# A change to a kernel

A Trainium2 kernel in Tile. Each change is traced through the code before it is run; then its result is given, and at the end why.

## The inputs

From the reference program:

~~~python
D_MODEL = 1024
BATCH = 1
SEQ = 256
DEPTH = 1
DEC_BATCH = 1
DEC_SEQ = 1024
PAST_LEN = 256
GRID_W = 64
HEAD_DIM = 64
GROUP_W = D_MODEL // 4
MIX_W = 4 * GROUP_W
LRU_W = GROUP_W
LRU_BLOCKS = 4
CONV_W = 4
LRU_C = 8.0
GQA_HEADS = GROUP_W // HEAD_DIM
GQA_KV = GQA_HEADS // 2
NAT_HEADS = GROUP_W // HEAD_DIM
NAT_WR = 8
NAT_WC = 16
RET_HEADS = GROUP_W // HEAD_DIM
RET_CHUNK = 128
D_FF = 11 * D_MODEL // 4
Q_BLOCK = 128
ROPE_BASE = 10000.0
EPS = 1e-6
NEG_INF = -1e30
N_MOD = 9
COL_WIDTHS = (LRU_W, LRU_W,
              GQA_HEADS * HEAD_DIM, GQA_KV * HEAD_DIM, GQA_KV * HEAD_DIM,
              GROUP_W, GROUP_W, GROUP_W,
              GROUP_W, GROUP_W, GROUP_W, GROUP_W)
IN_COLS = 2 * LRU_W + (GQA_HEADS + 2 * GQA_KV) * HEAD_DIM + 3 * GROUP_W + 4 * GROUP_W
kernel_name = 'hybrid_diffusion_prefix_trunk_step'
f32 = jnp.float32
_first_inputs = setup_inputs
_narrow_inputs = setup_inputs
~~~

The reference program's inputs, by name, type and shape:

~~~text
x_prompt: float32 [1, 256, 1024]
x_sample: float32 [1, 1024, 1024]
cache_b_k: float32 [1, 1, 256, 2, 64]
cache_b_v: float32 [1, 1, 256, 2, 64]
cache_c_k: float32 [1, 1, 256, 4, 64]
cache_c_v: float32 [1, 1, 256, 4, 64]
state_lru: float32 [1, 1, 2, 256]
state_ret: float32 [1, 1, 2, 4, 64, 64]
c: float32 [1, 1024]
c_ctx: float32 [1024]
w_mod: float32 [1, 1024, 9216]
b_mod: float32 [1, 9216]
norm_g: float32 [1, 3, 1024]
ffn_w_in: float32 [1, 2, 1024, 5632]
ffn_w_out: float32 [1, 2, 2816, 1024]
w_in: float32 [1, 1024, 2816]
w_out: float32 [1, 1024, 1024]
conv_w: float32 [1, 4, 256]
conv_b: float32 [1, 256]
lru_w_r: float32 [1, 2, 4, 64, 64]
lru_b_r: float32 [1, 2, 256]
lru_w_i: float32 [1, 2, 4, 64, 64]
lru_b_i: float32 [1, 2, 256]
lru_lambda: float32 [1, 2, 256]
gqa_qn: float32 [1, 64]
gqa_kn: float32 [1, 64]
nat_qn: float32 [1, 64]
nat_kn: float32 [1, 64]
nat_bias: float32 [1, 4, 15, 31]
ret_decay: float32 [1, 2, 4]
ret_gn: float32 [1, 256]
~~~

## The kernel

This version passes the check below. Parts that the changes do not touch are left out, as marked.

~~~python
from contextlib import ExitStack
import numpy as np
import concourse.bass as bass
import concourse.tile as tile
from concourse import mybir
from concourse._compat import with_exitstack
F32 = mybir.dt.float32
F32R = mybir.dt.float32r
AF = mybir.ActivationFunctionType
ALU = mybir.AluOpType
AX = mybir.AxisListType
PSUM = bass.MemoryType.PSUM
DRAM = bass.MemoryType.DRAM
P = 128
D = 1024
KT = 8
NLAT = 1024
NCTX = 256
T = NLAT + NCTX
FF = 2816
NFF = FF // P
EPS = 1e-6
CHUNKS = [(0, 512), (512, 512), (1024, 256)]
W5 = 1288
CO = NLAT + 3
KR0 = [0, 0, 0, 2, 4, 6, 8, 8]
SM_FIELDS = [
    ("norm_g", 24), ("bmod", 72), ("conv_w", 8), ("conv_b", 2), ("b_r", 4), ("b_i", 4),
    ("lam", 4), ("decay", 8), ("st_lru", 4), ("gn", 2), ("pos", 4),
]
SM = {}
_o = 0
for _n, _w in SM_FIELDS:
    SM[_n] = (_o, _w)
    _o += _w
NSM = _o
def tok_chunk(t):
    return (t // 4, (t % 4) * P)
@with_exitstack
def trunk_kernel(ctx: ExitStack, tc: tile.TileContext, I: dict, O: dict):
    nc = tc.nc
    V, S, G, TE = nc.vector, nc.scalar, nc.gpsimd, nc.tensor
    def pool(**kw):
        return ctx.enter_context(tc.tile_pool(**kw))
    cp = pool(name="cp", bufs=1)
    hp = pool(name="hp", bufs=1)
    m2 = pool(name="m2", bufs=5)
    rp = pool(name="rp", bufs=2)
    dp = pool(name="dp", bufs=1, space=DRAM)
    def opened(**kw):
        cm = tc.tile_pool(**kw)
        return cm, cm.__enter__()
    def closed(cm):
        cm.__exit__(None, None, None)
    wp_cm, wp = opened(name="wp", bufs=1, side="right")
    wm_cm, wm = opened(name="wm", bufs=2, side="right")
    t5_cm, t5 = opened(name="t5", bufs=12)
    def T5(dt=F32, name="t5t"):
        return t5.tile([P, W5], dt, name=name, tag="t5")
    def M2(dt=F32, name="m2t"):
        return m2.tile([P, 512], dt, name=name, tag="m2")
    ident = cp.tile([P, P], F32, name="ident")
    identr = cp.tile([P, P], F32R, name="identr")
    ones = cp.tile([P, P], F32, name="ones")
    small = cp.tile([P, NSM], F32, name="small")
    eps = cp.tile([P, 1], F32, name="eps")
    cs32 = cp.tile([P, KT, 32], F32, name="cs32")
    modT = cp.tile([P, 9, KT, 2], F32, name="modT")
    scl = cp.tile([P, 3, KT, 2], F32, name="scl")
    def smv(name, i=0, n=1):
        o, w = SM[name]
        return small[:, o + i:o + i + n]
    def load_split(src, n=1024):
        raw = wp.tile([P, 1024], F32, name="raw", tag="raw", bufs=2)
        hi = wp.tile([P, 1024], F32R, name="whi", tag="whi", bufs=4)
        lo = wp.tile([P, 1024], F32R, name="wlo", tag="wlo", bufs=4)
        with tc.high_priority():
            nc.sync.dma_start(raw[:, :n], src)
            S.copy(hi[:, :n], raw[:, :n])
            V.tensor_tensor(lo[:, :n], raw[:, :n], hi[:, :n].bitcast(F32), ALU.subtract)
        return hi, lo
    def split(hi, lo, src):
        S.copy(hi, src)
        V.tensor_tensor(lo, src, hi.bitcast(F32), ALU.subtract)
    x = [None] * KT
    nc.sync.dma_start(small, I["small"])
    cv = M2(name="cv")
    nc.sync.dma_start(cv[:, :16], I["cvec"])
    for d in range(KT):
        x[d] = T5(name=f"x{d}")
    for c, (t0, n) in enumerate(CHUNKS[:1]):
        for d in range(KT):
            nc.sync.dma_start(x[d][:, t0:t0 + n], I["xT"][:, d, t0:t0 + n])
    nc.sync.dma_start(ident, I["ident"])
    V.tensor_copy(identr, ident)
    V.memset(ones, 1.0)
    V.memset(eps, EPS)
    V.memset(cs32, 0.0)
    S.activation(cs32[:, :, 0:2], cv[:, :16].rearrange("p (k v) -> p k v", v=2), AF.Silu)
    psA = tc.tile_pool(name="psA", bufs=1, space=PSUM)
    pA = psA.__enter__()
    def PG(name="pg"):
        return pA.tile([P, 512], F32, name=name, tag="g", bufs=4)
    def PT_(dt=F32, name="ptb"):
        return pA.tile([P, 512], dt, name=name, tag="t", bufs=4)
    def mod_section(s):
        ps = PT_(name="mps")
        for k in range(KT):
            w = wm.tile([P, 1024], F32, name="wmt", tag="wmt")
            nc.sync.dma_start(w, I["wmod"][s, k])
            for c in range(4):
                TE.matmul(ps[32 * c:32 * c + 32, 0:256], cs32[:, k, :], w[:, c * 256:(c + 1) * 256],
                          start=(k == 0), stop=(k == KT - 1))
        msb = M2(name="msb")
        S.copy(msb[:, 0:256], ps[:, 0:256])
        pt = PT_(name="mpt")
        for hf in range(2):
            TE.transpose(pt[:, hf * P:(hf + 1) * P], msb[:, hf * P:(hf + 1) * P], ident)
        o, _ = SM["bmod"]
        bm = small[:, o + 8 * s:o + 8 * s + 8].rearrange("p (c h) -> p h c", h=2)
        for hf in range(2):
            V.tensor_tensor(
                modT[:, s].rearrange("p (c h) v -> p h c v", h=2)[:, hf],
                pt[:, hf * P:(hf + 1) * P].rearrange("p (c r) -> p c r", r=32)[:, :, 0:2],
                bm[:, hf, :, None].to_broadcast([P, 4, 2]), ALU.add)
        if s % 3 == 1:
            n = s // 3
            V.scalar_tensor_tensor(
                scl[:, n].rearrange("p k v -> p (k v)"), modT[:, s].rearrange("p k v -> p (k v)"), 1.0,
                scl[:, n].rearrange("p k v -> p (k v)"), ALU.add, ALU.mult)
        if s in (2, 8):
            V.tensor_scalar(modT[:, s], modT[:, s], 0.5, None, ALU.mult)
    V.tensor_copy(scl.rearrange("p n k v -> p (n k) v"),
                  smv("norm_g", 0, 24)[:, :, None].to_broadcast([P, 24, 2]))
    mod_section(0)
    mod_section(1)
    for c, (t0, n) in enumerate(CHUNKS):
        if c:
            for d in range(KT):
                nc.sync.dma_start(x[d][:, t0:t0 + n], I["xT"][:, d, t0:t0 + n])
    def norm_chunk(n, hh, hl, c):
        t0, w = CHUNKS[c]
        nb = w // P
        v = 1 if c == 2 else 0
        acc = [None, None]
        for d in range(KT):
            sq = M2(name="sq")
            S.activation(sq[:, :w], x[d][:, t0:t0 + w], AF.Square)
            i = 0 if d < 6 else 1
            if acc[i] is None:
                acc[i] = sq
            else:
                (G if i == 0 else V).tensor_tensor(acc[i][:, :w], acc[i][:, :w], sq[:, :w], ALU.add)
        st = PT_(name="nst")
        for tb in range(nb):
            for i in range(2):
                TE.matmul(st[:, tb:tb + 1], acc[i][:, tb * P:(tb + 1) * P], ones[:, 0:1],
                          start=(i == 0), stop=(i == 1))
        rt = rp.tile([P, 4], F32, name="rt", tag="rt")
        S.activation(rt[:, :nb], st[:, :nb], AF.Sqrt, bias=eps, scale=1.0 / D)
        V.reciprocal(rt[:, :nb], rt[:, :nb])
        rs = PT_(name="nrs")
        for tb in range(nb):
            dg = rp.tile([P, P], F32, name="dg", tag="dg")
            V.tensor_scalar(dg, ident, rt[:, tb:tb + 1], None, ALU.mult)
            TE.matmul(rs[:, tb * P:(tb + 1) * P], ones, dg, start=True, stop=True)
        for d in range(KT):
            t = M2(name="nt")
            V.scalar_tensor_tensor(t[:, :w], x[d][:, t0:t0 + w], scl[:, n, d, v:v + 1], rs[:, :w],
                                   ALU.mult, ALU.mult)
            S.activation(hh[c][:, d, :], t[:, :w], AF.Identity, bias=modT[:, 3 * n, d, v:v + 1])
            V.scalar_tensor_tensor(hl[c][:, d, :], t[:, :w], modT[:, 3 * n, d, v:v + 1],
                                   hh[c][:, d, :].bitcast(F32), ALU.add, ALU.subtract)
    def new_h():
        hh = [hp.tile([P, KT, w], F32R, name=f"hh{c}", tag=f"hh{c}") for c, (_, w) in enumerate(CHUNKS)]
        hl = [hp.tile([P, KT, w], F32R, name=f"hl{c}", tag=f"hl{c}") for c, (_, w) in enumerate(CHUNKS)]
        return hh, hl
    def gemm_fm(ps, whi, wlo, hh, hl, c):
        w = CHUNKS[c][1]
        for k in range(KT):
            ws = slice(k * P, (k + 1) * P)
            TE.matmul(ps[:, :w], whi[:, ws], hh[c][:, k, :], start=(k == 0), stop=False)
            TE.matmul(ps[:, :w], whi[:, ws], hl[c][:, k, :], start=False, stop=False)
            TE.matmul(ps[:, :w], wlo[:, ws], hh[c][:, k, :], start=False, stop=(k == KT - 1))
    BL = 2
    def ffn(n, gate, hh, hl, after_block=None, done=None):
        nb = NFF // BL
        for b in range(nb):
            js = [b * BL + jj for jj in range(BL)]
            wab, us = {}, {}
            def fetch(j):
                wab[j] = (load_split(I["w1"][n, j, 0]), load_split(I["w1"][n, j, 1]))
                us[j] = (T5(F32R, "uh"), T5(F32R, "ul"))
            def unit(j, c):
                t0, w = CHUNKS[c]
                pa, pb = PG("pa"), PG("pb")
                gemm_fm(pa, *wab[j][0], hh, hl, c)
                gemm_fm(pb, *wab[j][1], hh, hl, c)
                s = M2(name="silu")
                S.activation(s[:, :w], pa[:, :w], AF.Silu)
                u = M2(name="u")
                V.tensor_tensor(u[:, :w], s[:, :w], pb[:, :w], ALU.mult)
                uh, ul = us[j]
                split(uh[:, t0:t0 + w], ul[:, t0:t0 + w], u[:, :w])
            if b == 0:
                for j in js:
                    fetch(j)
                for c in range(3):
                    for j in js:
                        unit(j, c)
            else:
                for j in js:
                    fetch(j)
                    for c in range(3):
                        unit(j, c)
            wo = {j: load_split(I["w2"][n, j]) for j in js}
            if after_block:
                after_block(b)
            for c, (t0, w) in enumerate(CHUNKS):
                v = 1 if c == 2 else 0
                for d in range(KT):
                    po = PG("po")
                    ds_ = slice(d * P, (d + 1) * P)
                    for j in js:
                        uh, ul = us[j]
                        hi, lo = wo[j]
                        uhc, ulc = uh[:, t0:t0 + w], ul[:, t0:t0 + w]
                        TE.matmul(po[:, :w], hi[:, ds_], uhc, start=(j == js[0]), stop=False)
                        TE.matmul(po[:, :w], hi[:, ds_], ulc, start=False, stop=False)
                        TE.matmul(po[:, :w], lo[:, ds_], uhc, start=False, stop=(j == js[-1]))
                    V.scalar_tensor_tensor(x[d][:, t0:t0 + w], po[:, :w], modT[:, gate, d, v:v + 1],
                                           x[d][:, t0:t0 + w], ALU.mult, ALU.add)
                if b == nb - 1:
                    done(c)
    hh, hl = new_h()
    for c in range(3):
        norm_chunk(0, hh, hl, c)
    order = [2, 3, 4, 5, 6, 7, 8]
    lo_, _ = SM["lam"]
    vv = small[:, lo_:lo_ + 12]
    tiny = cp.tile([P, 10, 12], F32, name="tiny")
    nl = tiny[:, 7, 0:4]
    pl = tiny[:, 8, 0:4]
    lg = tiny[:, 9, 0:8]
    xi = cp.tile([P, 2, 4], F32, name="xi")
    zeta = cp.tile([P, 2, 4], F32, name="zeta")
    g128 = cp.tile([P, 8], F32, name="g128")
    Mt = cp.tile([P, 4, P], F32, name="Mt")
    def tables():
        ab, z, sden, s1, s2, acc, spv = (tiny[:, i] for i in range(7))
        V.scalar_tensor_tensor(ab, vv, -1.0, vv, ALU.mult, ALU.max)
        S.activation(z, ab, AF.Exp, scale=-1.0)
        V.tensor_scalar(sden, z, 2.0, None, ALU.add)
        V.reciprocal(sden, sden)
        V.tensor_tensor(s1, z, sden, ALU.mult)
        V.tensor_tensor(s2, s1, s1, ALU.mult)
        V.tensor_scalar(acc, s2, 2.0 / 17, 2.0 / 15, ALU.mult, ALU.add)
        for m in (13, 11, 9, 7, 5, 3, 1):
            V.tensor_tensor(acc, acc, s2, ALU.mult)
            V.tensor_scalar(acc, acc, 2.0 / m, None, ALU.add)
        V.tensor_tensor(acc, acc, s1, ALU.mult)
        V.tensor_scalar(spv, vv, -1.0, 0.0, ALU.mult, ALU.max)
        V.tensor_tensor(spv, spv, acc, ALU.add)
        V.tensor_scalar(nl, spv[:, 0:4], -8.0, None, ALU.mult)
        V.tensor_scalar(pl, spv[:, 0:4], 8.0, None, ALU.mult)
        V.tensor_scalar(lg, spv[:, 4:12], -1.0, None, ALU.mult)
        for dr in range(2):
            S.activation(xi[:, dr], lg[:, 4 * dr:4 * dr + 4], AF.Exp, scale=smv("pos", dr))
            S.activation(zeta[:, dr], lg[:, 4 * dr:4 * dr + 4], AF.Exp, scale=smv("pos", 2 + dr))
        S.activation(g128, lg, AF.Exp, scale=128.0)
        V.tensor_scalar(zeta, zeta, 0.125, None, ALU.mult)
        rtab = M2(name="rtab")
        nc.sync.dma_start(rtab, I["rtab"])
        mtmp = M2(name="mtmp")
        for h in range(4):
            S.activation(Mt[:, h], rtab[:, 0:128], AF.Exp, scale=lg[:, h:h + 1])
            S.activation(mtmp[:, 0:128], rtab[:, 128:256], AF.Exp, scale=lg[:, 4 + h:5 + h])
            V.tensor_tensor(Mt[:, h], Mt[:, h], rtab[:, 256:384], ALU.mult)
            V.tensor_tensor(mtmp[:, 0:128], mtmp[:, 0:128], rtab[:, 384:512], ALU.mult)
            V.tensor_tensor(Mt[:, h], Mt[:, h], mtmp[:, 0:128], ALU.add)
    def after(b):
        if b < len(order):
            mod_section(order[b])
        if b == len(order):
            tables()
    xs = dp.tile([KT, P, T], F32, name="xs")
    h2 = {}
    def done1(c):
        t0, w = CHUNKS[c]
        if not h2:
            h2[0] = new_h()
        norm_chunk(1, *h2[0], c)
        for d in range(KT):
            nc.sync.dma_start(xs[d][:, t0:t0 + w], x[d][:, t0:t0 + w])
    ffn(0, 2, hh, hl, after_block=after, done=done1)
    hh, hl = h2[0]
    closed(t5_cm)
    closed(wm_cm)
    sp_cm, sp = opened(name="sp", bufs=4)
    t5_cm, t5 = opened(name="t5m", bufs=10)
    xa, ga = [None] * 2, [None] * 2
    wA = [load_split(I["wfm"][i]) for i in range(4)]
    for f in range(2):
        xa[f] = T5(name=f"xa{f}")
        V.memset(xa[f][:, 0:2], 0.0)
        V.memset(xa[f][:, 1026:1029], 0.0)
        V.memset(xa[f][:, 1285:1286], 0.0)
        ga[f] = T5(name=f"ga{f}")
    for c, (t0, n) in enumerate(CHUNKS):
        for i in (0, 2, 1, 3):
            ps = PG("pa_")
            gemm_fm(ps, *wA[i], hh, hl, c)
            f = i % 2
            if i < 2:
                o = t0 + 2 if c < 2 else 1029
                S.copy(xa[f][:, o:o + n], ps[:, :n])
            else:
                o = t0 if c < 2 else CO
                S.copy(ga[f][:, o:o + n], ps[:, :n])
    W = CO + NCTX
    SEG = [(0, 512), (512, 512), (CO, 256)]
    hfin = sp.tile([P, 2, 2], F32, name="hfin", bufs=1)
    ya = [None] * 2
    def a_process(f):
        gw = wpool_g[f]
        xc = T5(name="xc")
        cw, _ = SM["conv_w"]
        V.tensor_scalar(xc[:, :W], xa[f][:, 0:W], small[:, cw + 4 * f:cw + 4 * f + 1], None, ALU.mult)
        for i in range(1, 4):
            V.scalar_tensor_tensor(xc[:, :W], xa[f][:, i:i + W], small[:, cw + 4 * f + i:cw + 4 * f + i + 1],
                                   xc[:, :W], ALU.mult, ALU.add)
        V.tensor_scalar(xc[:, :W], xc[:, :W], smv("conv_b", f), None, ALU.add)
        rr, ii = [None] * 2, [None] * 2
        for dr in range(2):
            rr[dr], ii[dr] = T5(name="rr"), T5(name="ii")
            for gi, dst, bn in ((0, rr[dr], "b_r"), (1, ii[dr], "b_i")):
                V.memset(dst[:, NLAT:CO], 0.0)
                for (o, n) in SEG:
                    ps = PG("pgate")
                    TE.matmul(ps[:, :n], gw[:, (2 * gi + dr) * P:(2 * gi + dr + 1) * P], xc[:, o:o + n],
                              start=True, stop=True)
                    S.activation(dst[:, o:o + n], ps[:, :n], AF.Sigmoid, bias=smv(bn, 2 * dr + f))
        tt = [None] * 2
        for dr in range(2):
            q = 2 * dr + f
            tt[dr] = T5(name="tt")
            V.tensor_tensor(ii[dr][:, :W], ii[dr][:, :W], xc[:, :W], ALU.mult)
            S.activation(tt[dr][:, :W], rr[dr][:, :W], AF.Tanh, scale=pl[:, q:q + 1])
            S.activation(rr[dr][:, :W], rr[dr][:, :W], AF.Exp, scale=nl[:, q:q + 1])
            for (o, n) in ((0, 512), (512, 515), (CO, 256)):
                n = min(n, 512)
                a2 = M2(name="a2")
                G.tensor_tensor(a2[:, :n], rr[dr][:, o:o + n], rr[dr][:, o:o + n], ALU.mult)
                V.scalar_tensor_tensor(tt[dr][:, o:o + n], a2[:, :n], 1.0, tt[dr][:, o:o + n], ALU.add, ALU.mult)
        for dr in range(2):
            S.activation(tt[dr][:, :W], tt[dr][:, :W], AF.Sqrt)
            V.tensor_tensor(ii[dr][:, :W], ii[dr][:, :W], tt[dr][:, :W], ALU.mult)
            for (o, n, ini) in ((0, NLAT, smv("st_lru", 2 * dr + f)), (CO, NCTX, 0.0)):
                sl = slice(o, o + n) if dr == 0 else slice(o + n - 1, o - 1 if o else None, -1)
                V.tensor_tensor_scan(tt[dr][:, sl], rr[dr][:, sl], ii[dr][:, sl], ini, ALU.mult, ALU.add)
        S.activation(ga[f][:, :NLAT], ga[f][:, :NLAT], AF.Gelu_apprx_tanh)
        S.activation(ga[f][:, CO:W], ga[f][:, CO:W], AF.Gelu_apprx_tanh)
# ... lines 363 to 365 left out
        for (o, n) in ((0, NLAT), (CO, NCTX)):
            G.tensor_tensor(tt[0][:, o:o + n], tt[0][:, o:o + n], tt[1][:, o:o + n], ALU.add)
            V.tensor_tensor(y[:, o:o + n], y[:, o:o + n], tt[0][:, o:o + n], ALU.mult)
        ya[f] = y
    gwt = sp.tile([P, 1024], F32, name="gwt", bufs=1)
    nc.sync.dma_start(gwt.rearrange("p (f n) -> p f n", f=2), I["gw"].rearrange("f p n -> p f n"))
    wpool_g = [gwt[:, 0:512], gwt[:, 512:1024]]
    def gemm_tm(ps, wts, nk, n, t):
        c, o = tok_chunk(t)
        for k in range(KT):
            hi, lo = wts[k // nk]
            ks = slice((k % nk) * n, (k % nk) * n + n)
            TE.matmul(ps[:, :n], hh[c][:, k, o:o + P], hi[:, ks], start=(k == 0), stop=False)
            TE.matmul(ps[:, :n], hl[c][:, k, o:o + P], hi[:, ks], start=False, stop=False)
            TE.matmul(ps[:, :n], hh[c][:, k, o:o + P], lo[:, ks], start=False, stop=(k == KT - 1))
    sfin = sp.tile([P, 4, 64], F32, name="sfin", bufs=1)
    yd = [None] * 2
    dsc = dp.tile([2, 10, P, 384], F32, name="dsc")
    gsc = dp.tile([2, P, T], F32, name="gsc")
    def d_gemm(p):
        w = load_split(I["wfm"][4 + p])
        for c, (t0, n) in enumerate(CHUNKS):
            ps = PG("pgd")
            gemm_fm(ps, *w, hh, hl, c)
            g = M2(name="graw")
            S.copy(g[:, :n], ps[:, :n])
            nc.sync.dma_start(gsc[p][:, t0:t0 + n], g[:, :n])
        wts = [load_split(I["wd"][p, kk], 768) for kk in range(4)]
        for t in range(10):
            ps = PG("pd")
            gemm_tm(ps, wts, 2, 384, t)
            r = M2(name="draw")
            (S.copy if t % 2 else V.tensor_copy)(r[:, :384], ps[:, :384])
            nc.sync.dma_start(dsc[p, t], r[:, :384])
    def d_load(p):
        gd, qt, kt, vt = T5(name="gd"), T5(name="dq"), T5(name="dk"), T5(name="dv")
        for i, dst in enumerate((qt, kt, vt)):
            nc.sync.dma_start(dst[:, :T].rearrange("p (t e) -> p t e", e=P),
                              dsc[p, :, :, i * P:(i + 1) * P].rearrange("t p e -> p t e"))
        nc.sync.dma_start(gd[:, :T], gsc[p])
        S.activation(gd[:, :T], gd[:, :T], AF.Silu)
        return gd, qt, kt, vt
    def d_process(p, gd, qt, kt, vt):
        osb = T5(name="dosb")
        Sb = T5(name="dstate")[:, :1280].rearrange("p (e t d) -> p e t d", e=2, d=64)
        Sst = [Sb[:, 0], Sb[:, 1]]
        for e in range(2):
# ... lines 413 to 421 left out
            for t in range(10):
                kz = sp.tile([P, 2, 64], F32, name="kz", tag="kz", bufs=3)
                ksl = kt[:, t * P + 64 * e:t * P + 64 * e + 64]
                for dr in range(2):
                    G.tensor_scalar(kz[:, dr], ksl, zeta[:, dr, h:h + 1], None, ALU.mult)
                dst = up[:, t * 64:(t + 1) * 64] if t < 8 else upc[:, (t - 8) * 64:(t - 7) * 64]
                TE.matmul(dst, kz.rearrange("p a b -> p (a b)"), vt[:, t * P + 64 * e:t * P + 64 * e + 64],
                          start=True, stop=True)
            def step(out, prev, u, sl, dr):
                V.scalar_tensor_tensor(out, prev, g128[sl, 4 * dr + h:4 * dr + h + 1], u, ALU.mult, ALU.add)
            f_, b_ = slice(0, 64), slice(64, 128)
            for i in range(7):
# ... lines 434 to 440 left out
        for t in range(10):
# ... lines 442 to 444 left out
            qx = sp.tile([P, 2, 2, 64], F32, name="qx", tag="qx", bufs=2)
            TE.transpose(po[:, 128:256], qt[:, ts_], ident)
            TE.transpose(po[:, 256:384], kt[:, ts_], ident)
            qkT = sp.tile([P, 2, P], F32, name="qkT", tag="qkT", bufs=2)
            S.copy(qkT.rearrange("p a b -> p (a b)"), po[:, 128:384])
            for e in range(2):
                h = 2 * p + e
                es = slice(64 * e, 64 * e + 64)
                sT = psS[:, 0:P] if e == 0 else po[:, 384:512]
                TE.matmul(sT, qkT[es, 1], qkT[es, 0], start=True, stop=True)
                for dr in range(2):
# ... lines 456 to 458 left out
            sm = sp.tile([P, 2, P], F32, name="smk", tag="smk", bufs=2)
            V.tensor_tensor(sm[:, 0], psS[:, 0:P], Mt[:, 2 * p], ALU.mult)
            V.tensor_tensor(sm[:, 1], po[:, 384:512], Mt[:, 2 * p + 1], ALU.mult)
            qxT = sp.tile([P, 2, P], F32, name="qxT", tag="qxT", bufs=2)
# ... lines 463 to 468 left out
        stt = sp.tile([P, 20, 6], F32, name="bst", tag="bst", bufs=1)
        mv = sp.tile([P, 20, 2], F32, name="bmv", tag="bmv", bufs=1)
# ... lines 471 to 475 left out
        rs = sp.tile([P, 20], F32, name="brs", tag="brs", bufs=1)
        S.activation(rs, mv[:, :, 1], AF.Sqrt, bias=eps)
        V.reciprocal(rs, rs)
        V.tensor_tensor(ov, ov, mv[:, :, 0:1].to_broadcast([P, 20, 64]), ALU.subtract)
        V.tensor_tensor(ov, ov, rs[:, :, None].to_broadcast([P, 20, 64]), ALU.mult)
        for t0 in range(0, 10, 4):
            n = min(4, 10 - t0)
# ... lines 483 to 485 left out
            sl = slice(t0 * P, (t0 + n) * P)
            V.scalar_tensor_tensor(gd[:, sl], pt[:, :n * P], smv("gn", p), gd[:, sl], ALU.mult, ALU.mult)
        yd[p] = gd
    bwq = sp.tile([P, 6, 64], F32, name="bwq", bufs=1)
    cwq = sp.tile([P, 8, 64], F32, name="cwq", bufs=1)
# ... lines 491 to 494 left out
    def head_norm(raw, nh, wq):
        sq = M2(name="hsq")
        n = nh * 64
        G.tensor_tensor(sq[:, :n], raw[:, :n], raw[:, :n], ALU.mult)
        ss = sp.tile([P, 8], F32, name="hss", tag="hss")
        V.tensor_reduce(ss[:, :nh], sq[:, :n].rearrange("p (h e) -> p h e", e=64), AX.X, ALU.add)
        S.activation(ss[:, :nh], ss[:, :nh], AF.Sqrt, bias=eps, scale=1.0 / 64)
        V.reciprocal(ss[:, :nh], ss[:, :nh])
        rv = raw[:, :n].rearrange("p (h e) -> p h e", e=64)
        V.tensor_tensor(rv, rv, ss[:, :nh, None].to_broadcast([P, nh, 64]), ALU.mult)
        V.tensor_tensor(rv, rv, wq[:, :nh], ALU.mult)
    csc = dp.tile([10, P, 768], F32, name="csc")
    bsc = dp.tile([10, P, 512], F32, name="bsc")
    def c_gemm():
        wts = [load_split(I["wc"][kk]) for kk in range(4)]
        for t in range(10):
            ps = PG("pc_")
            gemm_tm(ps, wts, 2, 512, t)
            raw = M2(name="craw")
            S.copy(raw, ps)
            head_norm(raw, 8, cwq)
            nc.sync.dma_start(csc[t][:, 0:512], raw)
            if t >= 8:
                nc.sync.dma_start(O["ck"][(t - 8) * P:(t - 7) * P, :], raw[:, 256:512])
        wts = [load_split(I["wcv"][kk]) for kk in range(2)]
        for t in range(10):
            ps = PG("pcv")
            gemm_tm(ps, wts, 4, 256, t)
            raw = M2(name="cvraw")
            V.tensor_copy(raw[:, 0:256], ps[:, 0:256])
            nc.sync.dma_start(csc[t][:, 512:768], raw[:, 0:256])
            if t >= 8:
                nc.sync.dma_start(O["cv"][(t - 8) * P:(t - 7) * P, :], raw[:, 0:256])
    def b_gemm():
        wts = [load_split(I["wb"][kk]) for kk in range(4)]
        for t in range(10):
            ps = PG("pb_")
            gemm_tm(ps, wts, 2, 512, t)
            raw = M2(name="braw")
            S.copy(raw, ps)
            head_norm(raw, 6, bwq)
            if t < 8:
                rope = sp.tile([P, 2, 32, 2], F32, name="rope", tag="rope", bufs=2)
                nc.sync.dma_start(rope.rearrange("p a f two -> p (a f two)"), I["rope"][:, t * P:(t + 1) * P])
                rv = raw[:, :384].rearrange("p (h f two) -> p h f two", h=6, two=2)
                t2 = M2(name="rt2")
                t2v = t2[:, :384].rearrange("p (h f two) -> p h f two", h=6, two=2)
# ... lines 542 to 570 left out
    psB = tc.tile_pool(name="psB", bufs=1, space=PSUM)
    pB = psB.__enter__()
    ap_cm, ap = opened(name="ap", bufs=2)
    def PS2():
        return pB.tile([P, 1024], F32, name="ps2", tag="s2", bufs=2)
    def PS1():
        return pB.tile([P, 2, 256], F32, name="ps1", tag="s1", bufs=1)
    def PTB(dt=F32):
        return pB.tile([P, 512], dt, name="ptb2", tag="t", bufs=2)
    def PY():
        return pB.tile([P, P], F32, name="py", tag="y", bufs=1)
    def load_q(src, t, pr):
        q = ap.tile([P, P], F32, name="qld", tag="qld", bufs=3)
        nc.sync.dma_start(q, src[t][:, pr * P:(pr + 1) * P])
        qv = q.rearrange("p (h e) -> p h e", e=64)
        q3 = ap.tile([P, 2, 3, 64], F32R, name="q3", tag="q3", bufs=2)
# ... lines 587 to 589 left out
        qT = ap.tile([P, 2, 2, P], F32R, name="qT", tag="qT", bufs=2)
# ... lines 591 to 597 left out
    def qk(out, qT, e, kap):
        TE.matmul(out, qT[:, e, 0], kap, start=True, stop=False)
        TE.matmul(out, qT[:, e, 1], kap, start=False, stop=True)
    def pv(grp, pr, t, probs, vtiles):
        c, o = tok_chunk(t)
        py = PY()
        pts = []
        for e in range(2):
            vt = vtiles(e)
            pT = ap.tile([P, T], F32, name="pT", tag="pT", bufs=3)
# ... lines 608 to 631 left out
    def softmax_tail(probs, sums, n):
        rs = ap.tile([P, 2], F32, name="rsm", tag="rsm")
        V.tensor_reduce(rs, sums, AX.X, ALU.add)
        V.reciprocal(rs, rs)
        for e in range(2):
            V.tensor_scalar(probs[e][:, :n], probs[e][:, :n], rs[:, e:e + 1], None, ALU.mult)
    def new_probs():
        return [ap.tile([P, T], F32, name="prob", tag="prob", bufs=4) for _ in range(2)]
    def k_to_T(k_ap, nkv, dst):
        kd = M2(F32R, "kd").rearrange("p (h a e) -> p h a e", h=4, a=2)
        split(kd[:, :nkv, 0], kd[:, :nkv, 1], k_ap)
        pt = PTB(F32R)
        for kv in range(nkv):
            TE.transpose(pt[:, kv * P:(kv + 1) * P], kd[:, kv].rearrange("p a b -> p (a b)"), identr)
        for kv in range(nkv):
            (S.copy if kv % 2 else V.tensor_copy)(dst(kv), pt[:, kv * P:(kv + 1) * P].bitcast(F32))
    def load_k(src, nkv, lat, cxt, t):
        kr = M2(name="kr")
        nc.sync.dma_start(kr[:, 0:64 * nkv], src[t][:, 256:256 + 64 * nkv])
        if t >= 8:
            dst = lambda h: cxt[:, h * 256 + (t - 8) * P:h * 256 + (t - 7) * P]
        else:
            dst = lambda h: lat[h][:, t * P:(t + 1) * P]
        k_to_T(kr[:, 0:64 * nkv].rearrange("p (h e) -> p h e", e=64), nkv, dst)
    def cache_keys(src, lat, h):
        kc = M2(name="kcache")
        nc.sync.dma_start(kc[:, 0:256], src[h])
        S.copy(lat[h][0:64, NLAT:T], kc[0:64, 0:256])
        kh = M2(F32R, "kch")
        S.copy(kh[64:128, 0:256], kc[64:128, 0:256])
        V.tensor_tensor(lat[h][64:128, NLAT:T], kc[64:128, 0:256], kh[64:128, 0:256].bitcast(F32), ALU.subtract)
    bkC = ap.tile([P, 512], F32R, name="bkC", bufs=1)
    bkT = [ap.tile([P, T], F32R, name=f"bkT{h}", bufs=1) for h in range(2)]
    bv = ap.tile([P, T], F32, name="bv", bufs=1)
    bvc = ap.tile([P, 2, P], F32, name="bvc", bufs=1)
    ckC = ap.tile([P, 1024], F32R, name="ckC", bufs=1)
    cvv = [ap.tile([P, T], F32, name=f"cvv{p}", bufs=1) for p in range(2)]
    ckT = [ap.tile([P, T], F32R, name=f"ckT{h}", bufs=1) for h in range(4)]
    cvc = ap.tile([P, 2, 256], F32, name="cvc", bufs=1)
    class Ctx:
        def __init__(self, grp, src, t, pr, kT, vap):
            self.grp, self.src, self.t, self.pr, self.kT, self.vap = grp, src, t, pr, kT, vap
        def prep(self):
            self.qT = load_q(self.src, self.t, self.pr)
        def front(self):
            s1 = PS1()
            for e in range(2):
                qk(s1[:, e], self.qT, e, self.kT(2 * self.pr + e))
            nm = ap.tile([P, 2], F32, name="nm", tag="nm")
            V.tensor_reduce(nm, s1, AX.X, ALU.max, negate=True)
            sums = ap.tile([P, 2, 1], F32, name="sums1", tag="sums1")
            self.probs = new_probs()
            for e in range(2):
                S.activation(self.probs[e][:, :256], s1[:, e], AF.Exp, bias=nm[:, e:e + 1], accum_out=sums[:, e])
            softmax_tail(self.probs, sums, 256)
        def back(self):
            pv(self.grp, self.pr, self.t, self.probs,
               lambda e: [(i * P, P, self.vap(2 * self.pr + e, i)) for i in range(2)])
    class Gqa:
        def __init__(self, t, pr):
            self.t, self.pr = t, pr
        def prep(self):
            self.qT = load_q(bsc, self.t, self.pr)
        def front(self):
# ... lines 696 to 699 left out
            nm1 = ap.tile([P, 2], F32, name="nm1", tag="nm1")
            V.tensor_reduce(nm1, s1, AX.X, ALU.max, negate=True)
            nm2 = ap.tile([P, 2], F32, name="nm2", tag="nm2")
            nm = ap.tile([P, 2], F32, name="nmb", tag="nmb")
            sums = ap.tile([P, 2, 2], F32, name="sums2", tag="sums2")
# ... lines 705 to 714 left out
        def back(self):
            pr = self.pr
            pv(1, pr, self.t, self.probs,
               lambda e: [(i * P, P, bv[:, i * P + 64 * pr:i * P + 64 * pr + 64]) for i in range(8)]
               + [(NLAT + i * P, P, bvc[:, i, 64 * pr:64 * pr + 64]) for i in range(2)])
    bias_of = {}
    def load_bias(pr):
        bi = ap.tile([P, 1152], F32, name="bint", tag="bint", bufs=1)
        be = []
        for e in range(2):
            b = ap.tile([P, 896], F32, name="bedge", tag="bedge", bufs=2)
            nc.sync.dma_start(b, I["bedge"][2 * pr + e])
            nc.sync.dma_start(bi[:, e * 576:(e + 1) * 576], I["bint"][2 * pr + e])
            be.append(b)
        bias_of[pr] = (bi, be)
    class Nat:
        def __init__(self, pr, i):
            self.pr, self.i = pr, i
            self.kr0 = KR0[i]
            self.nrow = 9 if 2 <= i <= 5 else 8
        def prep(self):
            if self.i == 0:
                load_bias(self.pr)
            self.qT = load_q(csc, self.i, self.pr)
        def front(self):
# ... lines 740 to 744 left out
            mx = ap.tile([P, 2, 2], F32, name="mx", tag="mx")
            nm = ap.tile([P, 2], F32, name="nmc", tag="nmc")
            sums = ap.tile([P, 2, 2], F32, name="sums3", tag="sums3")
            for e in range(2):
# ... lines 749 to 754 left out
                if nrow == 9:
                    bias = bi[:, e * 576:(e + 1) * 576]
                else:
                    j0 = kr0 - 2 * i + 7
                    bias = be[e][:, (j0 - 1) * 64:(j0 - 1) * 64 + 512]
                V.tensor_tensor_reduce(probs[e][:, 0:nk], s[:, 0:nk], bias, 1.0, -3.0e38, ALU.add, ALU.max,
                                       mx[:, e, 0:1])
                V.tensor_reduce(mx[:, e, 1:2], s[:, nk:n], AX.X, ALU.max)
# ... lines 763 to 771 left out
            def vt(e):
                out = []
                for r in range(0, nrow - 1, 2):
                    tt_ = (kr0 + r) // 2
                    out.append((r * 64, P, cvv[pr][:, tt_ * P + 64 * e:tt_ * P + 64 * e + 64]))
                for a in range(2):
                    out.append((nk + a * P, P, cvc[:, a, pr * P + 64 * e:pr * P + 64 * e + 64]))
                if nrow == 9:
                    tt_ = (kr0 + 8) // 2
                    out.append((512, 64, cvv[pr][:64, tt_ * P + 64 * e:tt_ * P + 64 * e + 64]))
                return out
# ... lines 783 to 790 left out
    units += [Ctx(1, bsc, t, pr, lambda h: bkC[:, (h // 2) * 256:(h // 2) * 256 + 256],
                  lambda h, i: bv[:, (8 + i) * P + 64 * (h // 2):(8 + i) * P + 64 * (h // 2) + 64])
              for t in (8, 9) for pr in range(2)]
    nB = len(units)
    units += [Nat(pr, i) for pr in range(2) for i in range(8)]
    units += [Ctx(2, csc, t, pr, lambda h: ckC[:, h * 256:h * 256 + 256],
                  lambda h, i: cvv[h // 2][:, (8 + i) * P + 64 * (h % 2):(8 + i) * P + 64 * (h % 2) + 64])
              for t in (8, 9) for pr in range(2)]
    def c_v():
        for pr in range(2):
            nc.sync.dma_start(cvv[pr].rearrange("p (t e) -> p t e", e=P),
                              csc[:, :, 512 + pr * P:512 + (pr + 1) * P].rearrange("t p e -> p t e"))
        nc.sync.dma_start(cvc, I["cvc"])
    side = [c_v]
    side += [lambda t=t: load_k(csc, 4, ckT, ckC, t) for t in range(10)]
    side += [lambda h=h: cache_keys(I["ckT"], ckT, h) for h in range(4)]
    units[0].prep()
    units[1].prep()
    units[0].front()
    for n in range(len(units)):
        if n + 2 < len(units):
            units[n + 2].prep()
        if n + 1 < len(units):
            units[n + 1].front()
        units[n].back()
        if n >= 1 and side:
            side.pop(0)()
        if n == nB - 3:
            while side:
                side.pop(0)()
    closed(ap_cm)
    psB.__exit__(None, None, None)
    psA = tc.tile_pool(name="psC", bufs=1, space=PSUM)
    pA = psA.__enter__()
    wp_cm, wp = opened(name="wp2", bufs=1, side="right")
    t5_cm, t5 = opened(name="t5b", bufs=12)
    h3 = {}
    def wo_unit(d, w, c):
        t0, n = CHUNKS[c]
        v = 1 if c == 2 else 0
        ps = PG("pwo")
        gemm_fm(ps, *w, yh, yl, c)
        V.scalar_tensor_tensor(x[d][:, t0:t0 + n], ps[:, :n], modT[:, 5, d, v:v + 1],
                               x[d][:, t0:t0 + n], ALU.mult, ALU.add)
    for d in range(KT):
        x[d] = T5(name=f"xr{d}")
        nc.sync.dma_start(x[d][:, :T], xs[d])
    for d in range(4):
# ... lines 839 to 842 left out
    for c in range(3):
        for d in range(4, 8):
            wo_unit(d, ws[d - 4], c)
        if not h3:
            h3[0] = new_h()
        norm_chunk(2, *h3[0], c)
    hh, hl = h3[0]
    def done2(c):
        t0, w = CHUNKS[c]
        for d in range(KT):
            nc.sync.dma_start(O["yT"][:, d, t0:t0 + w], x[d][:, t0:t0 + w])
    ffn(1, 8, hh, hl, done=done2)
    closed(t5_cm)
    closed(wp_cm)
    psA.__exit__(None, None, None)
def _pack(inp):
    a = {k: np.ascontiguousarray(np.asarray(v)) for k, v in inp.items()}
    f = np.float32
    C = np.ascontiguousarray
    out = {}
    xx = np.concatenate([a["x_sample"][0], a["x_prompt"][0]], axis=0)
    out["xT"] = C(xx.T.reshape(KT, P, T).transpose(1, 0, 2))
    cv = np.stack([a["c"][0], a["c_ctx"]], axis=-1)
    out["cvec"] = C(cv.reshape(KT, P, 2).transpose(1, 0, 2).reshape(P, 16))
    out["wmod"] = C(a["w_mod"][0].reshape(KT, P, 9, D).transpose(2, 0, 1, 3))
    out["w1"] = C(a["ffn_w_in"][0].reshape(2, KT, P, 2, NFF, P).transpose(0, 4, 3, 2, 1, 5).reshape(2, NFF, 2, P, D))
    out["w2"] = C(a["ffn_w_out"][0].reshape(2, NFF, P, D))
    w = a["w_in"][0]
    def cols(cs, nk):
        n = len(cs)
        return C(w[:, cs].reshape(KT // nk, nk, P, n).transpose(0, 2, 1, 3).reshape(KT // nk, P, nk * n))
    r = np.arange
    out["wfm"] = np.stack([cols(r(o, o + P), 8)[0] for o in (0, 128, 256, 384, 2560, 2688)])
    out["wd"] = np.stack([cols(np.concatenate([r(o + P * p, o + P * p + P) for o in (1792, 2048, 2304)]), 2)
                          for p in range(2)])
    out["wb"] = cols(r(512, 1024), 2)
    out["wc"] = cols(r(1024, 1536), 2)
    out["wcv"] = cols(r(1536, 1792), 4)
    out["wo"] = C(a["w_out"][0].reshape(KT, P, KT, P).transpose(2, 1, 0, 3).reshape(KT, P, D))
    pos = r(P).astype(f)[:, None]
    bc = lambda v: np.broadcast_to(np.asarray(v).reshape(1, -1), (P, np.asarray(v).size))
    ft = lambda v: np.asarray(v).reshape(-1, P).T
    sm = {
        "norm_g": ft(a["norm_g"][0]),
        "bmod": ft(a["b_mod"][0]),
        "conv_w": a["conv_w"][0].reshape(4, 2, P).transpose(2, 1, 0).reshape(P, 8),
        "conv_b": ft(a["conv_b"][0]),
        "b_r": ft(a["lru_b_r"][0]),
# ... lines 891 to 894 left out
        "gn": ft(a["ret_gn"][0]),
        "pos": np.concatenate([pos + 1, 128 - pos, 127 - pos, pos], axis=1),
    }
    out["small"] = C(np.concatenate([sm[n].astype(f) for n, _ in SM_FIELDS], axis=1))
    out["ident"] = np.eye(P, dtype=f)
    i, j = r(P)[None, :], r(P)[:, None]
    out["rtab"] = C(np.concatenate([np.maximum(i - j, 0), np.maximum(j - i, 0), 0.125 * (i >= j), 0.125 * (j >= i)],
                                   axis=1).astype(f))
    gw = np.zeros((2, P, 2, 2, P), f)
    for gi, nm in enumerate(("lru_w_r", "lru_w_i")):
        for dr in range(2):
            for b in range(4):
                o = 64 * (b % 2)
                gw[b // 2, o:o + 64, gi, dr, o:o + 64] = a[nm][0, dr, b]
    out["gw"] = gw.reshape(2, P, 512)
    out["st_ret"] = a["state_ret"][0, 0]
    hb = lambda v, n: np.broadcast_to(v[None, None, :], (P, n, 64))
    out["bwq"] = C(np.concatenate([hb(a["gqa_qn"][0], 4), hb(a["gqa_kn"][0], 2)], axis=1))
    out["cwq"] = C(np.concatenate([hb(a["nat_qn"][0], 4), hb(a["nat_kn"][0], 4)], axis=1))
    t = r(NLAT)
    inv = (f(10000.0) ** (-r(16, dtype=f) / f(16))).astype(f)
    ang = np.concatenate([(t // 64).astype(f)[:, None] * inv, (t % 64).astype(f)[:, None] * inv], axis=-1)
    co, si = np.cos(ang).astype(f), np.sin(ang).astype(f)
    rp = np.concatenate([np.stack([co, co], -1).reshape(NLAT, 64), np.stack([-si, si], -1).reshape(NLAT, 64)], axis=1)
    out["rope"] = C(rp.reshape(8, P, P).transpose(1, 0, 2).reshape(P, 1024))
    def kdup(k):
        kt = k.transpose(1, 2, 0)
        return C(np.concatenate([kt, kt], axis=1))
    out["bkT"] = kdup(a["cache_b_k"][0, 0])
    out["ckT"] = kdup(a["cache_c_k"][0, 0])
    out["bvc"] = C(a["cache_b_v"][0, 0].reshape(2, P, P).transpose(1, 0, 2))
    out["cvc"] = C(a["cache_c_v"][0, 0].reshape(2, P, 256).transpose(1, 0, 2))
    q, k = r(64)[:, None], r(64)[None, :]
    cs = np.clip(q - 8, 0, 48)
# ... lines 929 to 933 left out
    def blk(jt, jb):
        top = full[:, jt] if jt is not None else neg
        bot = full[:, jb] if jb is not None else neg
        return np.concatenate([top, bot], axis=1)
    out["bedge"] = C(np.concatenate([blk(jj, jj - 1) for jj in range(1, 15)], axis=2))
    out["bint"] = C(np.concatenate([blk(jj if jj < 11 else None, jj - 1 if jj > 3 else None)
                                    for jj in range(3, 12)], axis=2))
    return out
_OUTS = {
    "yT": (P, KT, T), "bk": (NCTX, P), "bv": (NCTX, P), "ck": (NCTX, 256), "cv": (NCTX, 256),
    "lru": (P, 2, 2), "ret": (P, 4, 64),
}
def _unpack(o):
    y = o["yT"].transpose(2, 1, 0).reshape(T, D)
    c = np.ascontiguousarray
    return (
        c(y[NLAT:][None]), c(y[:NLAT][None]),
        o["bk"].reshape(1, 1, NCTX, 2, 64), o["bv"].reshape(1, 1, NCTX, 2, 64),
        o["ck"].reshape(1, 1, NCTX, 4, 64), o["cv"].reshape(1, 1, NCTX, 4, 64),
        c(o["lru"].transpose(1, 2, 0).reshape(1, 1, 2, 256)),
        c(o["ret"].reshape(2, 64, 4, 64).transpose(0, 2, 1, 3)[None, None]),
    )
def kernel(**inputs):
# ... lines 957 to 960 left out
    for name, arr in _pack(inputs).items():
        arrays[f"in_{name}"] = arr
        ins[name] = nc.dram_tensor(f"in_{name}", arr.shape, mybir.dt.from_np(arr.dtype), kind="ExternalInput").ap()
    for name, shape in _OUTS.items():
        outs[name] = nc.dram_tensor(f"out_{name}", shape, F32, kind="ExternalOutput").ap()
    with tile.TileContext(nc) as tc:
        trunk_kernel(tc, ins, outs)
    r = run_bass_kernel_spmd(nc, [arrays], core_ids=[0])
    return _unpack({n: r.results[0][f"out_{n}"] for n in _OUTS})
~~~

## The check

Each version is built for the chip and then run in the instruction-level simulator with its race detector on. The run must end, and the outputs must be finite and agree with the reference within bounds. A version can fail by a data race, a semaphore race, a deadlock, NaN or inf, wrong values, a read of memory that it has not written, or a refusal by the build. The simulator fills memory that was never written with NaN and refuses most reads of bytes that still belong to an earlier tile. Tile gives a tile its slot at its first write; tiles of one tag take their slots in the order in which the code first writes them, while other ready work may be reordered; a deadlock over slots is found when the kernel is built.

## Change 1, to the kernel above

~~~diff
--- before.py
+++ after.py
@@ -6,6 +6,7 @@
 from concourse._compat import with_exitstack
 F32 = mybir.dt.float32
 F32R = mybir.dt.float32r
+BF16 = mybir.dt.bfloat16
 AF = mybir.ActivationFunctionType
 ALU = mybir.AluOpType
 AX = mybir.AxisListType
@@ -23,6 +24,7 @@
 CHUNKS = [(0, 512), (512, 512), (1024, 256)]
 W5 = 1288
 CO = NLAT + 3
+AHEAD = 400
 KR0 = [0, 0, 0, 2, 4, 6, 8, 8]
 SM_FIELDS = [
     ("norm_g", 24), ("bmod", 72), ("conv_w", 8), ("conv_b", 2), ("b_r", 4), ("b_i", 4),
@@ -53,7 +55,7 @@
     def closed(cm):
         cm.__exit__(None, None, None)
     wp_cm, wp = opened(name="wp", bufs=1, side="right")
-    wm_cm, wm = opened(name="wm", bufs=2, side="right")
+    cb_cm, cbp = opened(name="cbp", bufs=1, side="right")
     t5_cm, t5 = opened(name="t5", bufs=12)
     def T5(dt=F32, name="t5t"):
         return t5.tile([P, W5], dt, name=name, tag="t5")
@@ -74,7 +76,7 @@
         raw = wp.tile([P, 1024], F32, name="raw", tag="raw", bufs=2)
         hi = wp.tile([P, 1024], F32R, name="whi", tag="whi", bufs=4)
         lo = wp.tile([P, 1024], F32R, name="wlo", tag="wlo", bufs=4)
-        with tc.high_priority():
+        with tc.high_priority(offset=AHEAD):
             nc.sync.dma_start(raw[:, :n], src)
             S.copy(hi[:, :n], raw[:, :n])
             V.tensor_tensor(lo[:, :n], raw[:, :n], hi[:, :n].bitcast(F32), ALU.subtract)
@@ -106,7 +108,8 @@
     def mod_section(s):
         ps = PT_(name="mps")
         for k in range(KT):
-            w = wm.tile([P, 1024], F32, name="wmt", tag="wmt")
+            tag = ("raw", "whi", "wlo")[k % 3] if s < 2 else "raw"
+            w = wp.tile([P, 1024], F32, name="wmt", tag=tag, bufs=2 if tag == "raw" else 4)
             nc.sync.dma_start(w, I["wmod"][s, k])
             for c in range(4):
                 TE.matmul(ps[32 * c:32 * c + 32, 0:256], cs32[:, k, :], w[:, c * 256:(c + 1) * 256],
@@ -123,6 +126,8 @@
                 modT[:, s].rearrange("p (c h) v -> p h c v", h=2)[:, hf],
                 pt[:, hf * P:(hf + 1) * P].rearrange("p (c r) -> p c r", r=32)[:, :, 0:2],
                 bm[:, hf, :, None].to_broadcast([P, 4, 2]), ALU.add)
+        mod_finish(s)
+    def mod_finish(s):
         if s % 3 == 1:
             n = s // 3
             V.scalar_tensor_tensor(
@@ -130,6 +135,16 @@
                 scl[:, n].rearrange("p k v -> p (k v)"), ALU.add, ALU.mult)
         if s in (2, 8):
             V.tensor_scalar(modT[:, s], modT[:, s], 0.5, None, ALU.mult)
+    cb = cbp.tile([P, 2, D], F32, name="cb")
+    def mod_section_dve(s, f):
+        w = wp.tile([P, D], F32, name="wmt", tag="raw", bufs=2)
+        nc.sync.dma_start(w, I["wmodT"][s - 3, f])
+        for v in range(2):
+            junk = m2.tile([P, D], BF16, name="junk", tag="m2")
+            V.tensor_tensor_reduce(junk[:, :D], w, cb[:, v], 1.0, 0.0, ALU.mult, ALU.add, modT[:, s, f, v:v + 1])
+        V.tensor_tensor(modT[:, s, f], modT[:, s, f], smv("bmod", 8 * s + f).to_broadcast([P, 2]), ALU.add)
+        if f == KT - 1:
+            mod_finish(s)
     V.tensor_copy(scl.rearrange("p n k v -> p (n k) v"),
                   smv("norm_g", 0, 24)[:, :, None].to_broadcast([P, 24, 2]))
     mod_section(0)
@@ -183,7 +198,7 @@
             TE.matmul(ps[:, :w], whi[:, ws], hl[c][:, k, :], start=False, stop=False)
             TE.matmul(ps[:, :w], wlo[:, ws], hh[c][:, k, :], start=False, stop=(k == KT - 1))
     BL = 2
-    def ffn(n, gate, hh, hl, after_block=None, done=None):
+    def ffn(n, gate, hh, hl, after_block=None, done=None, after_unit=None):
         nb = NFF // BL
         for b in range(nb):
             js = [b * BL + jj for jj in range(BL)]
@@ -202,6 +217,8 @@
                 V.tensor_tensor(u[:, :w], s[:, :w], pb[:, :w], ALU.mult)
                 uh, ul = us[j]
                 split(uh[:, t0:t0 + w], ul[:, t0:t0 + w], u[:, :w])
+                if after_unit:
+                    after_unit()
             if b == 0:
                 for j in js:
                     fetch(j)
@@ -235,7 +252,9 @@
     hh, hl = new_h()
     for c in range(3):
         norm_chunk(0, hh, hl, c)
-    order = [2, 3, 4, 5, 6, 7, 8]
+    nc.sync.dma_start(cb.rearrange("p v k -> p (v k)"), I["cb"])
+    S.activation(cb, cb, AF.Silu)
+    mods = [(sec, f) for sec in range(3, 9) for f in range(KT)]
     lo_, _ = SM["lam"]
     vv = small[:, lo_:lo_ + 12]
     tiny = cp.tile([P, 10, 12], F32, name="tiny")
@@ -279,10 +298,13 @@
             V.tensor_tensor(mtmp[:, 0:128], mtmp[:, 0:128], rtab[:, 384:512], ALU.mult)
             V.tensor_tensor(Mt[:, h], Mt[:, h], mtmp[:, 0:128], ALU.add)
     def after(b):
-        if b < len(order):
-            mod_section(order[b])
-        if b == len(order):
+        if b == 0:
+            mod_section(2)
+        if b == 2:
             tables()
+    def after_unit():
+        if mods:
+            mod_section_dve(*mods.pop(0))
     xs = dp.tile([KT, P, T], F32, name="xs")
     h2 = {}
     def done1(c):
@@ -292,10 +314,11 @@
         norm_chunk(1, *h2[0], c)
         for d in range(KT):
             nc.sync.dma_start(xs[d][:, t0:t0 + w], x[d][:, t0:t0 + w])
-    ffn(0, 2, hh, hl, after_block=after, done=done1)
+    ffn(0, 2, hh, hl, after_block=after, done=done1, after_unit=after_unit)
+    assert not mods
     hh, hl = h2[0]
     closed(t5_cm)
-    closed(wm_cm)
+    closed(cb_cm)
     sp_cm, sp = opened(name="sp", bufs=4)
     t5_cm, t5 = opened(name="t5m", bufs=10)
     xa, ga = [None] * 2, [None] * 2
@@ -864,7 +887,10 @@
     out["xT"] = C(xx.T.reshape(KT, P, T).transpose(1, 0, 2))
     cv = np.stack([a["c"][0], a["c_ctx"]], axis=-1)
     out["cvec"] = C(cv.reshape(KT, P, 2).transpose(1, 0, 2).reshape(P, 16))
-    out["wmod"] = C(a["w_mod"][0].reshape(KT, P, 9, D).transpose(2, 0, 1, 3))
+    wm = a["w_mod"][0].reshape(KT, P, 9, D).transpose(2, 0, 1, 3)
+    out["wmod"] = C(wm[:3])
+    out["wmodT"] = C(wm[3:].reshape(6, D, KT, P).transpose(0, 2, 3, 1))
+    out["cb"] = C(np.broadcast_to(np.concatenate([a["c"][0], a["c_ctx"]])[None], (P, 2 * D)))
     out["w1"] = C(a["ffn_w_in"][0].reshape(2, KT, P, 2, NFF, P).transpose(0, 4, 3, 2, 1, 5).reshape(2, NFF, 2, P, D))
     out["w2"] = C(a["ffn_w_out"][0].reshape(2, NFF, P, D))
     w = a["w_in"][0]
~~~

### Trace

1. The diff in order.
- `BF16` and `AHEAD = 400` are new constants.
- Pool `wm` (two 4096-byte slots, right side) goes; pool `cbp` (one slot, right side) takes its place.
- `load_split` runs under `tc.high_priority(offset=AHEAD)`.
- `mod_section` takes its weights from `wp` tags `raw`, `whi`, `wlo` for s < 2, and from `raw` otherwise.
- `mod_finish` is split out; `cb` and `mod_section_dve` are added, with `junk` in tag `m2`.
- `ffn` gains `after_unit`, called at the end of each unit.
- `cb` is loaded and passed through Silu after the first norm; `mods` lists 48 (section, f) pairs.
- `after` runs section 2 at b = 0 and `tables` at b = 2.
- `_pack` shortens `wmod`, and adds `wmodT` and `cb`.

2. Space. The removed pool held 2 × 1024 × 4 = 8192 bytes per partition. `cb = cbp.tile([P, 2, D], F32)` is 2 × 1024 × 4 = 8192 bytes. `junk` is 1024 × 2 = 2048 bytes, exactly the `M2` slot of 512 × 4. The `wmt` tiles are 4096 bytes, the size of the three tags that they join. No tag maximum grows and the sum is unchanged. `closed(cb_cm)` stands where `closed(wm_cm)` stood, with `cbp` opened last on the right side, so the stack order holds.

3. Do the new tag users keep the right slot counts? `bufs=2 if tag == "raw" else 4` agrees with `load_split`. For s = 0, k = 0, 3, 6 use `raw`, k = 1, 4, 7 use `whi`, k = 2, 5 use `wlo`. Each tile is written by one DMA and read by four matmuls that follow directly. An F32 tile in a tag that also holds F32R tiles is a matter of the tile's own dtype; each later `hi` and `lo` is rewritten by `S.copy` and the subtract before a matmul reads it. Nothing stale is read.

4. Can the shared `raw` tag lock up, now that hoisted loads and mod weights share two slots? Take block 1. Code order is fetch(j=2) with two raws, three units each followed by one mod `w`, fetch(j=3) with two raws, three more units, then the two w2 raws. First writes in one tag keep this order, so a hoisted raw cannot take a slot ahead of an earlier mod `w`. A mod `w` waits for an earlier raw, whose readers are the copy to `hi` and the subtract to `lo`; those wait for `whi`/`wlo` slots held by earlier units or earlier w2 products. All of these come earlier in the code. At the peak four `hi` tiles are live (two j's of two), and the w2 loads come after both j's units in code. Every slot wait points backward, so no cycle forms.

5. The `m2` tag has five slots. In a unit, `silu` and `u` are finished with at `split`, and only then is `after_unit()` called. Each `junk` is written once and never read, so it frees on completion of its own instruction. `tables` at b = 2 holds `rtab` and `mtmp`, two of five, with no junk called in between. In `norm_chunk` two accumulators and a square are live, and no mod call falls inside. Again each wait points backward; closed by `bufs=5`.

6. Counts. `nb = 22 // 2 = 11`, two j's, three chunks: 66 units against 48 pairs. The six units per block empty `mods` at the end of block 7. First trip: (3, 0), read from `I["wmodT"][0, 0]`. A middle trip: (5, 7) is pair 23, the last unit of block 3. Last: (8, 7) reads `I["wmodT"][5, 7]`. `assert not mods` holds. The second `ffn` passes no `after_unit`, so the default None skips the call.

7. Who writes modT before each read? Section 2 is computed in `after_block(0)`, before the first `modT[:, gate, ...]` with gate 2. `norm_chunk(1)` reads sections 3 and 4 (through `scl[:, 1]`) in `done1` at block 10; they end at unit 15. Sections 5, 6, 7, 8 are ready by block 7, before `wo_unit`, `norm_chunk(2)` and the second `ffn`. `mod_finish(s)` runs only when `f == KT - 1`, thus on all eight columns: s = 4 and 7 update `scl`, s = 8 halves. `scl` was filled from `norm_g` before section 0. Nothing unwritten is read.

8. Does the layout agree? `wm` is [9, k, p, out]. `wm[3:].reshape(6, D, KT, P)` merges (k, p) into the input index and splits out into (f, p); `transpose(0, 2, 3, 1)` gives [section, f, out p, input]. So `w[p, i]` = W[i, 128f + p] of the section, and each partition's dot product with `cb[:, v]` is the feature 128f + p. `cb` joins c[0] and c_ctx, so v = 0 and 1 keep the order of `cv`; the stack in `cv` already demands equal shapes. Silu is applied in place, after the DMA, on fp32. The bias column `8 * s + f` matches `ft(b_mod)`, whose row is 1024s + 128f. `after` no longer runs sections 3 to 8, and `wm[:3]` covers indices 0 to 2.

9. The reduce. `tensor_tensor_reduce(junk, w, cb[:, v], 1.0, 0.0, mult, add, modT[...])` follows the argument order in Nat, where `1.0, -3.0e38, add, max` puts the seed second; 0.0 is right for a sum. Both inputs are SBUF and start at partition 0, so the quadrant hang that the Trainium skill describes on its VectorE page does not apply. That page also gives fp32 internal compute. The accumulator output is a fp32 column; only the discarded product is bf16. Could the builder's low-precision check object to `junk`? The accumulated result goes to fp32 `modT`; the printed lines do not show a check on the elementwise output. This stays a small open risk.

10. Ordering between the accumulator and the bias add. Both run on the Vector queue, where the skill says queue position alone does not make a read after write safe. Here the modT column is a declared operand of a Tile tile, so a dependency with a wait is generated for it. The `to_broadcast([P, 2])` of a [P, 1] slice is a plain zero-step read. No race is left.

11. `tables` now runs at b = 2 instead of 7. Its inputs are `small`, loaded at the start, and `rtab`; its results are read only after the `ffn`. `high_priority(offset=AHEAD)` alters order preference only; its signature is not visible in these lines.

12. Weighing. No certain fault was found. The riskiest new access is the mod weight in `raw`, between hoisted loads; in-order first writes and the immediate use in `mod_section_dve` close it. What remains is a build refusal over the bf16 product, ranked above a slot deadlock. The forecast is a pass.

Verdict before the run: it passes the check (chance of passing: 77 in 100).

### Result

The version passed the check.

## Why change 1 passed

A near version deadlocked:

~~~text
DeadlockException: Deadlock detected!
Tile junk_635 (needed by I-636, InstCustomDveAnt from kernel.py::143) is waiting for a slot of tag 't5' of pool 't5' (bufs=12); all of that tag's slots are held by uh_498, uh_512, ul_499, ul_513, x0_89, x1_90, x2_91, x3_92, x4_93, x5_94, x6_95, x7_96.
Tile wmt_759 (needed by I-760, InstDMACopy from kernel.py::140) is waiting for a slot of tag 'raw' of pool 'wp' (bufs=2); all of that tag's slots are held by wmt_633, wmt_696.
If the tiles on a line above must be live at the same time, raise bufs= for their tag or give some of them another tag.
  line 991, in kernel: with tile.TileContext(nc) as tc:
~~~

From that version to this one:

~~~diff
--- before.py
+++ after.py
@@ -7,4 +7,5 @@
 F32 = mybir.dt.float32
 F32R = mybir.dt.float32r
+BF16 = mybir.dt.bfloat16
 AF = mybir.ActivationFunctionType
 ALU = mybir.AluOpType
@@ -140,5 +141,5 @@
         nc.sync.dma_start(w, I["wmodT"][s - 3, f])
         for v in range(2):
-            junk = T5(name="junk")
+            junk = m2.tile([P, D], BF16, name="junk", tag="m2")
             V.tensor_tensor_reduce(junk[:, :D], w, cb[:, v], 1.0, 0.0, ALU.mult, ALU.add, modT[:, s, f, v:v + 1])
         V.tensor_tensor(modT[:, s, f], modT[:, s, f], smv("bmod", 8 * s + f).to_broadcast([P, 2]), ALU.add)
~~~

The place most easily broken is the scratch output of the new reduce. `x` holds eight of the twelve `t5` slots through the whole `ffn`, and `fetch` takes `uh` and `ul` for each of two j's: 8 + 4 = 12. Those four are freed only after the block's w2 products, which the code writes after the block's last `after_unit()`.

In the near version `junk = T5(name="junk")` asks for a thirteenth. The message shows it: all `t5` slots held by `x0` to `x7`, two `uh`, two `ul`, and `junk_635` waiting. Its reduce is then stuck, so `wmt` tiles keep both `raw` slots and `wmt_759` waits too. The w2 loads that would lead to freeing `uh` and `ul` need `raw` slots after those `wmt` tiles; that link is read from the code, since the message names no w2 tile.

Here `junk = m2.tile([P, D], BF16, name="junk", tag="m2")` takes 1024 × 2 = 2048 bytes, one `m2` slot of 512 × 4. The `m2` tiles around it are short-lived: `silu` and `u` end at `split`, before `after_unit()`, and `junk` has no reader. The rule, that a tile waits until a slot of its tag is free, comes from the message; that the slot is taken at the first write comes from the check above.

The trace in hindsight. The forecast was right. Step 5 decided it: `junk` sits in `m2`, is never read, and comes after `silu` and `u` are used. It did not count the `t5` slots, so the tightness that the near version met stayed unseen. Step 4 is incomplete in one detail: "A mod `w` waits for an earlier raw, whose readers are the copy to `hi` and the subtract to `lo`" leaves out that, of three mod `w` tiles in a row on two `raw` slots, the third waits for the first, whose readers are the two reduces that write `junk`. That is the link on which `wmt_759` stuck in the near version; here `junk` gets its `m2` slot, so the step's conclusion stands. Its peak of four live `hi` tiles is right. Step 6 recounts correctly: 66 units, 48 pairs, pair 23 is (5, 7), eight blocks of six. Step 9's doubt over the bf16 product is settled for build and simulator; a chip was not run. Step 11 left the `high_priority` signature open; the build accepted it.

To carry over. When a change adds a scratch tile inside a loop that already holds long-lived tiles, count the tag's live slots at that point and check whether their release comes later in code than the new tile's write.
